# A change to a kernel

A Trainium2 kernel in raw Bass. Each change is traced through the code before it is run; then its result is given, and at the end why.

## The inputs

From the reference program:

~~~python
D_MODEL = 1024
BATCH = 1
SEQ = 512
DEPTH = 2
GRID_W = 64
CTX_LEN = 256
N_EVEN = (DEPTH + 1) // 2
N_ODD = DEPTH // 2
N_MOD = 6
ATT_WIDTH = D_MODEL // 2
HY_WIDTH = D_MODEL - ATT_WIDTH
ATT_V_DIM = 128
ATT_HEADS = ATT_WIDTH // ATT_V_DIM
ATT_QK_DIM = ATT_V_DIM // 2
Q_COLS = ATT_HEADS * 2 * ATT_QK_DIM
K_COLS = ATT_HEADS * 2 * ATT_QK_DIM
V_COLS = ATT_HEADS * ATT_V_DIM
KV_START = Q_COLS
HY_START = Q_COLS + K_COLS + V_COLS
HY_COLS = 3 * HY_WIDTH
IN_COLS = HY_START + HY_COLS
Q_BLOCK = 128
ROPE_BASE = 10000.0
HY_POS_EMB = 33
HY_FILTER_HIDDEN = 64
HY_SHORT_CONV = 3
HY_DECAY_TARGET = 1e-2
HY_FAST_DECAY_PCT = 0.3
HY_SLOW_DECAY_PCT = 1.5
HY_FILTER_STD = 0.005
POOL_WINDOWS = (2, 4, 8, 16)
POOL_GROUPS = len(POOL_WINDOWS)
POOL_GROUP_DIM = D_MODEL // POOL_GROUPS
D_FF = 4 * D_MODEL
NORM_EPS = 1e-6
SUBLN_EPS = 1e-5
LRU_WIDTH = D_MODEL
LRU_BLOCKS = 8
LRU_BLOCK_W = LRU_WIDTH // LRU_BLOCKS
CONV_W = 4
LRU_C = 8.0
MLA_HEADS = 8
QK_NOPE = 128
QK_ROPE = 64
def setup_inputs(seed=0):
    out = dict(first_inputs(seed))
    for name, value in second_inputs(seed + 1).items():
        if name != "x":
            out[name + "_2"] = value
    return out
def setup_inputs(seed=0):
    import zlib
    import numpy as np
    out = dict(_drawn_inputs(seed))
    spreads = {}
    factors = {'norm1_g': 3.292,
     'mix_b_out': 6.543,
     'lam_q1': 7.462,
     'lam_k1': 3.005,
     'lam_q2': 8.0,
     'lam_k2': 6.724,
     'subln_g': 5.003,
     'hy_conv_b': 8.0,
     'hy_pos_b1': 8.0,
     'hy_freq1': 8.0,
     'hy_pos_b2': 7.807,
     'hy_freq2': 8.0,
     'pool_scale': 4.847,
     'conv_b_2': 4.994,
     'lru_ba_2': 47.095,
     'lru_bx_2': 21.934,
     'q_norm_g_2': 8.0,
     'kv_norm_g_2': 8.0,
     'final_norm_g_2': 26.456}
    for name, (base, spread) in spreads.items():
        noise = np.random.default_rng([zlib.crc32(name.encode()), seed]).standard_normal(out[name].shape)
        drawn = base * np.exp(spread * noise) if base else spread * noise
        out[name] = jnp.asarray(drawn.astype(out[name].dtype))
    for name, factor in factors.items():
        out[name] = (out[name] * factor).astype(out[name].dtype)
    return out
~~~

## The kernel

This version passes the check below. Parts that the changes do not touch are left out, as marked.

~~~python
import math
import numpy as np
import concourse.bass as bass
from concourse import mybir
D, T, C = 1024, 512, 256
P = 128
KD = D // P
FF = 4 * D
F2 = -(-8 * D // (3 * 256)) * 256
SLOT = 2048
RING = 3
ADA_COLS = 384
ADA_N = 6 * D // ADA_COLS
ADA_DEEP = 4
CTX_ADA_N = -(-2 * D // ADA_COLS)
MODS_N = 6 * D // P
LATE_AT = CTX_ADA_N * ADA_COLS // P
LATE_N = MODS_N - LATE_AT
# ... lines 19 to 53 left out
class Stage:
    def __init__(self, index, name, slots, kt, mt):
# ... lines 56 to 60 left out
        self.ada = {}
def make_stages():
# ... lines 63 to 71 left out
    columns = [(0, LATE_AT + n, n) for n in range(LATE_N)]
    late = [(i, s) for i in range(4) for s in range(stages[i].slots)]
    for (i, s), count in zip(late, (1, 1, 3, 3, 5, 5, 3, 3, 3, 2, 1)):
        stages[i].ada[s] = columns[:count]
        del columns[:count]
    assert not columns
    for n, first in enumerate((5, 9, 18)):
        section = [(st, s) for st in stages[first:first + 4] for s in range(st.slots)][1:-1]
        for i, (st, s) in enumerate(section):
            at, to = (MODS_N * j // len(section) for j in (i, i + 1))
            st.ada[s] = [(n + 1, m, LATE_N + n * MODS_N + m) for m in range(at, to)]
# ... lines 83 to 90 left out
        self.sem = ctx.enter_context(nc.semaphore(name))
        self.step, self.raised, self.seen = step, 0, {}
    def next(self, me, n=1):
# ... lines 94 to 99 left out
    def count(self, ins, sig):
        sig.raised += 1
        self.last = (sig, sig.raised)
        return ins
# ... lines 104 to 106 left out
def build(nc, a, out):
# ... lines 108 to 112 left out
    with ctx:
# ... lines 114 to 138 left out
        ring_f = place("ring_f32", [P, RING, 4, T], at=wh_at)
# ... lines 140 to 142 left out
        big = place("big", [P, 32, T])
        ada_at = cursor[0]
        ada_w = place("ada_w", [P, 2, D])
        cond_row = place("cond_row", [P, D])
# ... lines 147 to 163 left out
        gainc = place("gain_ctx", [P, 8])
        decay4 = place("lru_decay", [P, 16])
        cols = place("cols", [P, 32])
        sp = place("softplus", [P, 3, 16])
        shift_acc = place("shift_acc", [P, 2 * P])
        shift_out = place("shift_out", [P, 2])
        warm = place("warm", [P, 1])
        eps12 = place("eps12", [P, 1])
        eps_ones = place("eps_ones", [P, P])
        hid_h = place("hidden_hi", [P, 16, T], f32r, at=big_at)
        hid_l = place("hidden_lo", [P, 16, T], f32r, at=big_at + 4 * 16 * T)
        ch = place("ctx_hi", [P, KD, C], f32r, at=small_at)
        cz = place("ctx_mod", [P, KD, C], at=small_at + 4 * KD * C)
        cl = place("ctx_lo", [P, KD, C], f32r, at=small_at + 4 * KD * C)
        lamp, eps6, eps5, lame, neglam, postg = (cols[:, 0:2], cols[:, 2:3], cols[:, 3:4], cols[:, 4:6],
                                                 cols[:, 6:7], cols[:, 7:8])
        fb = cols[:, 8:10]
        sums, rsum = cols[:, 16:20], cols[:, 20:24]
        negmax = cols[:, 12:16]
        q_bias = cols[:, 24:28]
        ps = ctx.enter_context(nc.psum_tensor("psum", [P, 8, T], f32))
        def B(i, n=T):
            return ps[:, i, 0:n]
        def V(name, j=0, n=1, p=P):
            return vec[0:p, VEC[name][0] + j:VEC[name][0] + j + n]
        signals = {}
        def S(name, step=1):
            if name not in signals:
                signals[name] = Signal(nc, ctx, name, step)
            return signals[name]
        def L(name):
            return S(name, 16)
        w_loaded = [L("w_loaded%d" % r) for r in range(RING)]
        w_hi_ready, w_split = S("w_hi_ready"), S("w_split")
        slots = [(st, s) for st in stages for s in range(st.slots)]
        taken, hid_hi_ready = S("taken"), S("hid_hi_ready")
        slot_done = S("slot_done")
# ... lines 201 to 207 stand in the diff
        ada_used, ada_cols, ada_read = S("ada_used"), S("ada_cols"), S("ada_read")
        mixed, mlp1, mlp2 = stages[0:5], stages[5:9], stages[9:13]
        apart = (0, 1, mixed[4].slot0, mixed[4].slot0 + 1)
        hybrid = [stages[13:22], stages[22:31]]
        sites = [Site(n, *x) for n, x in enumerate((
            (mlp1[0], (0, 24), True), (mlp2[0], (1, 24), False),
            (hybrid[0][0], (0, 0), False), (hybrid[0][5], (0, 24), True),
            (hybrid[1][0], (1, 0), False), (hybrid[1][5], (1, 24), True)))]
        site_of = {x.g0: x for x in sites}
        merged = sites[2]
        x_used, scaled = S("x_used"), S("scaled")
        part_squared, part_hi = S("part_squared"), S("part_hi")
        sum_added = S("sum_added")
        alone_h, alone_l = hid_h[:, 8:16, :], hid_l[:, 8:16, :]
        def unscaled(site):
            return (alone_h, alone_l) if site.apart else (xh, xl)
        first_sum, first_root = staging[:, 0, :], small[:, 4, :]
        engines = {n: Engine(nc, ctx, n) for n in ("sync", "scalar", "tensor", "vector", "gpsimd")}
        KT1 = big[:, 4:10, :].rearrange("p a t -> p (a t)").rearrange("p (h n) -> p h n", h=HEADS1)
        def four(x):
            return x.rearrange("p a t -> p (a t)").rearrange("p (t n) -> p t n", t=4)
        QK2 = ([small[:, 0, :], small[:, 1, :], small[:, 2, :], small[:, 3, :], rstd[:]],
               [big[:, 19 + n, :] for n in range(5)])
        V2 = (four(staging), four(big[:, 28:30, :]))
        first_norms = {T: (t1[:], rstd[:]), C: (big[:, 31, 0:C], staging[:, 0, 0:C])}
        tanh_of = (big[:, 28, :], staging[:, 0, :])
        latent2 = staging[:, 1, :]
        exp_rows = (big[:, 30, :], big[:, 31, :], sq[:, 0, :])
        steps2 = 4 * HEADS2
        w_q = extra[:, 4:6, :].rearrange("p a t -> p (a t)")[:, 0:768].rearrange("p (k n) -> p k n", k=2)
        w_k, w_v = extra[:, 5, 256:512], shift_acc[:, :]
        ahead = {2: (0, 1), 3: (2, 3), 4: (4, 5), 5: (6, 7), 6: (8,)}
        LRU_W = small[:, 0:4, :].rearrange("p a t -> p (a t)").rearrange("p (g n) -> p g n", g=16)
        steps1 = [(hd, q) for hd in range(HEADS1) for q in range(T // P)]
        def rows1(n):
            e = big[:, 24:27, :] if n % 2 == 0 else extra[:, 0:3, :]
            return e.rearrange("p a t -> p (a t)")[:, 0:KEYS1]
        other1 = extra[:, 3:6, :].rearrange("p a t -> p (a t)")[:, 0:KEYS1]
        ring_in = [raw[:, r, :].rearrange("p (a t) -> p a t", a=4) for r in range(RING)]
        decay, dft_in, dft_back = ring_in
        u_cols, u_spec = ring_f[:, 0], (ring_f[:, 1], ring_f[:, 2])
        taps_diff = xz[:, 4:8, :]
# ... lines 250 to 263 stand in the diff
            return uses1[2 * n:2 * n + 2] if 2 * n < len(uses1) else (None, None)
        for n, (hd, q) in enumerate(steps1):
            for name in (*fill_of(n), ("osum", hd - 1) if hd and q == 1 else None):
                if name:
                    fill_at[name] = len(fill_at) + 1
        fill_at["osum", HEADS1 - 1] = len(fill_at) + 1
        pads = small[:, 0:5, :].rearrange("p a t -> p (a t)")[:, 0:4 * (T + 2 * PAD)].rearrange("p (b n) -> p b n", b=4)
        block = ctx.enter_context(nc.Block())
        @block.sync
        def _(eng):
            me = engines["sync"]
            me.e = eng
            def load(dst, src, sig):
                me.count(eng.dma_start(dst, src).then_inc(L(sig).sem, 16), L(sig))
            def load_first_ada(n):
                b = n % ADA_DEEP
                if n >= ADA_DEEP:
                    eng.wait_ge(ada_cols.sem, n - ADA_DEEP + 1)
                for half in range(2):
                    eng.dma_start(first_w[:, b, half, :], a["ada_first"][2 * n + half]).then_inc(first_loaded[b].sem, 16)
            def load_slot(st, s):
                g = st.slot0 + s
                if g >= RING:
                    eng.wait_ge(slot_done.sem, g - RING + 1)
                eng.dma_start(raw[:, g % RING, 0:st.floats], a["w%d" % st.index][s]).then_inc(w_loaded[g % RING].sem, 16)
            def load_stage(st, first=0):
                for s in range(first, st.slots):
                    load_slot(st, s)
            load(vec[:], a["vec"], "vec_loaded")
            load_first_ada(0)
            for half in range(2):
                k4 = slice(4 * half, 4 * half + 4)
                load(h[:, k4, :], a["xT"].rearrange("(k p) t -> p k t", p=P)[:, k4, :], "x_loaded%d" % half)
            load(big[:, 0:4, :].rearrange("p a (b t) -> p (a b) t", t=C),
                 a["ctxT"].rearrange("(k p) t -> p k t", p=P), "ctx_loaded")
            for n in range(1, ADA_DEEP):
                load_first_ada(n)
# ... lines 301 to 306 left out
            load(cond_row[:], a["c_row"], "row_loaded")
# ... lines 308 to 332 left out
            load(cond_row[:], a["c_row"], "row_loaded")
# ... lines 334 to 344 left out
            eng.wait_ge(ada_read.sem, LATE_N + MODS_N)
            load(cond_row[:], a["c2_row"], "row_loaded")
            load(big[:, 8:12, :], a["pool_inv"].rearrange("g p t -> p g t"), "pool_loaded")
            load(big[:, 12:16, :], a["pool_w"].rearrange("p (a n) -> p a n", a=4), "pool_loaded")
            for st in mlp2:
                load_stage(st, 2 if st is mlp2[0] else 0)
            for l in range(2):
                load_slot(hybrid[l][0], 0)
                load_slot(hybrid[l][0], 1)
                load_slot(hybrid[l][0], 2)
                load(small[:, 0:4, :], a["lru_w"][l].rearrange("p (a n) -> p a n", a=4), "lru_loaded")
                for st in hybrid[l][:4]:
                    load_stage(st, 3 if st is hybrid[l][0] else 0)
                load_slot(hybrid[l][4], 0)
                load_slot(hybrid[l][4], 1)
                for pair in range(HEADS2 // 2):
                    if pair:
                        eng.wait_ge(S("proj_out").sem, 9 * (4 * l + pair))
                    load(w_q, a["w_uq"][l, pair].rearrange("k p n -> p k n"), "proj_loaded")
                    load(w_k, a["w_ukv"][l, pair, :, 0:256], "proj_loaded")
                    load(w_v, a["w_ukv"][l, pair, :, 256:512], "proj_loaded")
                load_stage(hybrid[l][4], 2)
                if l == 0:
                    eng.wait_ge(S("values2").sem, HEADS2)
                    load(cond_row[:], a["c2_row"], "row_loaded")
                for st in hybrid[l][5:]:
                    load_stage(st)
            for k in range(KD):
                eng.wait_ge(S("out_ready").sem, k + 1)
                load(out[k * P:(k + 1) * P, :], h[:, k, :], "stored")
            eng.wait_ge(L("stored").sem, 16 * (KD))
        @block.gpsimd
        def _(eng):
            me = engines["gpsimd"]
            me.e = eng
            g = nc.gpsimd
            def load_columns(stages):
                for st in stages:
                    for s in range(st.slots):
                        for layer, m, n in st.ada.get(s, ()):
                            if n in (0, LATE_N):
# ... lines 386 to 394 stand in the diff
                odd = odd_parts["u", part, f]
                me.count(g.tensor_tensor(plus, minus, odd, ALU.add).then_inc(me.done.sem, 1), me.done)
                eng.wait_ge(*me.own())
# ... lines 398 to 405 stand in the diff
        def _(eng):
            me = engines["tensor"]
            me.e = eng
            mm = nc.tensor.matmul
            def banks_free(g):
                st, s = slots[g]
                if g in site_of:
                    eng.wait_ge(scaled.sem, 2 * site_of[g].index + 2)
                elif st.takes:
                    eng.wait_ge(taken.sem, st.taken0 + (s + 1) * st.takes)
                else:
                    eng.wait_ge(evacuated.sem, st.evac0 + (s + 1) * st.outs)
            def three(o, w_h, w_l, x_h, x_l, first, last):
                mm(o, w_h, x_h, start=first, stop=False)
                mm(o, w_h, x_l, start=False, stop=False)
                return mm(o, w_l, x_h, start=False, stop=last)
            def slot(st, s, x_h, x_l, wait_k=None, x_read=None, order=None):
                g = st.slot0 + s
                r, b = g % 2, g % RING
                eng.wait_ge(w_split.sem, g + 1)
                if g >= 2:
                    banks_free(g - 2)
                if st.name == "v":
                    for o in range(KEYS1 // P):
                        dst = ps[:, 2 * r + (0, 1, 4)[o // 2], (o % 2) * 256:(o % 2) * 256 + 256]
                        for k in range(st.kt):
                            w = slice(k * 256, k * 256 + 256)
                            t = slice(o * P, o * P + P) if o < 4 else slice((o - 4) * P, (o - 3) * P)
                            t_h, t_l = (x_h[:, k, t], x_l[:, k, t]) if o < 4 else (ch[:, k, t], cl[:, k, t])
                            ins = three(dst, t_h, t_l, wh[:, b, w], wl[:, b, w], k == 0, k == st.kt - 1)
                else:
                    order = order or range(st.kt)
                    for k in order:
                        if wait_k:
                            wait_k(k)
                        for m in range(st.mt):
                            w = slice((k * st.mt + m) * P, (k * st.mt + m + 1) * P)
# ... lines 443 to 524 left out
            eng.wait_ge(L("ident_loaded").sem, L("ident_loaded").next(me))
# ... lines 526 to 544 left out
            def filter_layer(n):
                fill_free()
                if n == 0:
                    eng.wait_ge(L("filter_loaded").sem, L("filter_loaded").next(me, 4))
# ... lines 549 to 551 left out
                else:
                    eng.wait_ge(S("sines").sem, 1)
                    for r in range(2):
                        rows = slice(64 * r, 64 * r + 64)
                        ins = mm(ps[rows, 7, 0:256], small[rows, 6, 64:128], hidden1[rows, :],
                                 start=True, stop=True, tile_position=(64 * r, 64 * r))
                filled(ins)
            def taps(t, half):
                fill_free()
                if t == 0 and half == 0:
                    eng.wait_ge(L("filter_w_loaded").sem, L("filter_w_loaded").next(me, 2))
                    eng.wait_ge(S("sines").sem, 2)
                rows = slice(64 * (t // 2), 64 * (t // 2) + 64)
                filled(mm(B(7), hidden2[rows, t % 2 * P:(t % 2 + 1) * P], filter_w[rows, half, :], start=True, stop=True))
            def spectrum(of, part, f, odd):
                fill_free()
                if of == "u":
                    if (part, f, odd) == (0, 0, 0):
                        eng.wait_ge(L("dft_loaded").sem, L("dft_loaded").next(me))
                    src = u_cols
                else:
                    eng.wait_ge(S("taps_used").sem, 4)
                    src = taps_diff if part else taps_sum
                at = 256 * part + f * P
                for t in (2 * odd, 2 * odd + 1):
                    ins = mm(B(7), dft_in[:, t, at:at + P], src[:, t, :], start=t % 2 == 0, stop=t % 2 == 1)
                filled(ins)
            def fill(use):
                if use is None:
                    return
                if use[0] == "angle":
# ... lines 583 to 587 left out
            def back(j):
                if j == 0:
                    eng.wait_ge(S("product_ready").sem, 2)
                    eng.wait_ge(L("dft_back_loaded").sem, L("dft_back_loaded").next(me))
                    eng.wait_ge(S("exp1").sem, 2 * len(steps1))
                    eng.wait_ge(S("turned1").sem, len(steps1))
                for odd in range(2):
                    at = slice(256 * odd, 256 * odd + 256)
                    for i in range(4):
                        f, part = i // 2, i % 2
                        ins = mm(ps[:, 2 + j, at], k_spec[part][2 * f + odd][:, j * P:(j + 1) * P], dft_back[:, i, at],
# ... lines 599 to 633 left out
            eng.wait_ge(L("pool_loaded").sem, L("pool_loaded").next(me, 2))
# ... lines 635 to 644 left out
            for l in range(2):
                products(hybrid[l][0], xh, xl)
                eng.wait_ge(L("lru_loaded").sem, L("lru_loaded").next(me))
# ... lines 648 to 665 left out
                def proj2(pair, o):
                    if o == 0:
                        eng.wait_ge(L("proj_loaded").sem, L("proj_loaded").next(me, 3))
# ... lines 669 to 729 left out
        def _(eng):
# ... lines 731 to 733 left out
            def first_squares(tiles, n, at, loaded):
                for k, x in enumerate(tiles):
                    if k in loaded:
                        eng.wait_ge(L(loaded[k]).sem, 16)
# ... lines 738 to 753 left out
            def row_sigmoid(n):
                eng.wait_ge(L("row_loaded").sem, 16 * n)
                act(ada_w[:, 0, :], cond_row[:], ACT.Sigmoid).then_inc(S("row_sigmoid").sem, 1)
# ... lines 757 to 825 left out
            def angle_sine(st, s):
                if st is mlp1[1] and s in (2, 4):
                    eng.wait_ge(S("angles2").sem, S("angles2").next(me))
                    at = small[:, 5 if s == 2 else 6, :]
                    me.count(act(at, at, ACT.Sin).then_inc(S("sines2").sem, 1), S("sines2"))
# ... lines 831 to 863 left out
            eng.wait_ge(L("vec_loaded").sem, L("vec_loaded").next(me))
# ... lines 865 to 895 left out
            stage(mixed[2], lambda s, o, r, dst: act(
                dst[:, 0:256], ps[:, 2 * r + (0, 1, 4)[o // 2], (o % 2) * 256:(o % 2) * 256 + 256], ACT.Copy))
            def hyena_in(s, o, r, dst):
                j = 2 * s + o
                act(big[:, 16 + j if j < 8 else 20 + j, :], B(2 * r + o), ident_f, bias=conv_b1[:, j:j + 1], scale=V("conv_w1", j))
                return act(dst, B(2 * r + o), ident_f, bias=V("mix_b_in", 12 + j))
            stage(mixed[3], hyena_in)
            def exps1(n, use=None):
                for c in range(2):
                    if c == 1:
                        fill(use)
                    eng.wait_ge(S("negmax1").sem, S("negmax1").next(me))
                    if c == 0:
                        eng.wait_ge(S("turns1").sem, max(0, n - 1))
                        dst = rows1(n)
                    else:
                        eng.wait_ge(S("weights1").sem, max(0, n))
                        dst = other1
                    me.count(act(dst, ps[:, 2 * c:2 * c + 2, :].rearrange("p a t -> p (a t)")[:, 0:KEYS1],
                                         ACT.Exp, bias=negmax[:, 2 * (n % 2) + c:2 * (n % 2) + c + 1],
                                         accum_out=sums[:, 2 * (n % 2) + c:2 * (n % 2) + c + 1]).then_inc(S("exp1").sem, 1), S("exp1"))
                    eng.wait_ge(*me.own())
            def osq1(hd):
                eng.wait_ge(S("values1").sem, hd + 1)
                me.count(act(sq[:, 0, :], B(6), ACT.Square).then_inc(S("osq1").sem, 1), S("osq1"))
                eng.wait_ge(*me.own())
            def oroot1(hd):
                eng.wait_ge(S("fill_out").sem, fill_at["osum", hd])
                eng.wait_ge(S("root_used").sem, S("root_ready").raised)
                me.count(act(rstd[:], B(7), ACT.Ln, bias=eps5, scale=1.0 / P).then_inc(S("fill_read").sem, 1), S("fill_read"))
                eng.wait_ge(S("fill_read").sem, fill_at["osum", hd])
                me.count(act(rstd[:], rstd[:], ACT.Exp, scale=-0.5).then_inc(S("root_ready").sem, 1), S("root_ready"))
                eng.wait_ge(*me.own())
            def fill(use):
                if use is None or use[0] in ("angle", "tap"):
                    return
                eng.wait_ge(S("fill_out").sem, fill_at[use])
# ... lines 933 to 945 stand in the diff
            def sine(n):
                eng.wait_ge(S("angles").sem, n + 1)
                act((hidden1, hidden2)[n], ring_f[:, 2, 1, 0:256], ACT.Sin).then_inc(S("sines").sem, 1)
            exps1(0)
            for j in range(4):
                eng.wait_ge(S("u_turns").sem, j + 1)
                act(u_cols[:, :, j * P:(j + 1) * P], B(4 + j).rearrange("p (t n) -> p t n", n=P), ACT.Copy).then_inc(S("u_turned").sem, 1)
            for n, (hd, q) in enumerate(steps1):
                if n + 1 < len(steps1):
                    exps1(n + 1, fill_of(n)[0])
                eng.wait_ge(S("turns1").sem, n + 1)
                if q == 0:
                    eng.wait_ge(S("values1").sem, max(0, hd))
                me.count(act(small[:, 0:6, q * P:(q + 1) * P],
                                        ps[:, 4:6, :].rearrange("p a t -> p (a t)")[:, 0:KEYS1].rearrange("p (j t) -> p j t", t=P),
                                        ACT.Copy).then_inc(S("turned1").sem, 1), S("turned1"))
                eng.wait_ge(*me.own())
                if hd and q == 0:
                    osq1(hd - 1)
                fill(fill_of(n)[1])
                if n in (0, 2):
                    sine(n // 2)
                if hd and q == 1:
                    oroot1(hd - 1)
                if n == len(steps1) - 2:
                    eng.wait_ge(S("filter_sums").sem, 4)
                    split_hi(mixed[4].slot0)
            osq1(HEADS1 - 1)
            oroot1(HEADS1 - 1)
            eng.wait_ge(S("product_ready").sem, 2)
            split_hi(mixed[4].slot0 + 1)
            bias_out = V("mix_b_out", 0, 8)
            row_sigmoid(2)
            ready_root()
            for s in range(mixed[4].slots):
                evacuate(mixed[4], s, lambda s, o, r, dst: act(dst, B(2 * r + o), ident_f, bias=bias_out[:, 2 * s + o:2 * s + o + 1]))
                for m in (2 * s, 2 * s + 1):
                    eng.wait_ge(staging_used.sem, mixed[4].staged0 + m + 1)
                    tile_part(m, sites[0])
            scaled_his(sites[0])
            mlp(mlp1)
            root()
            for k in range(KD):
# ... lines 989 to 996 left out
            for l in range(2):
# ... lines 998 to 1052 left out
                def exps2(n):
# ... lines 1054 to 1057 left out
                    act(exp_rows[c][:, 0:keys], B(2 + c, keys), ACT.Exp, bias=negmax[:, c:c + 1],
                        accum_out=sums[:, c:c + 1]).then_inc(S("exp2").sem, 1)
# ... lines 1060 to 1085 left out
        def _(eng):
# ... lines 1087 to 1196 left out
                eng.wait_ge(*me.own())
                me.count(v.scalar_tensor_tensor(dst, scratch, -TWO_PI_MID, dst, ALU.mult, ALU.add).then_inc(me.done.sem, 1), me.done)
                eng.wait_ge(*me.own())
                me.count(v.scalar_tensor_tensor(dst, scratch, -TWO_PI_LO, dst, ALU.mult, ALU.add).then_inc(me.done.sem, 1), me.done)
                eng.wait_ge(*me.own())
                if turn:
                    me.count(v.tensor_scalar(dst, dst, turn * 2 * math.pi, None, ALU.add).then_inc(me.done.sem, 1), me.done)
                    eng.wait_ge(*me.own())
                return v.tensor_scalar(dst, dst, SIN_MAX, -SIN_MAX, ALU.min, ALU.max)
            def split_lo(g):
                st = slots[g][0]
                r, n = g % RING, st.floats
                eng.wait_ge(w_hi_ready.sem, g + 1)
                v.tensor_tensor(wl[:, r, 0:n], raw[:, r, 0:n], wh[:, r, 0:n].bitcast(f32), ALU.subtract).then_inc(w_split.sem, 1)
            def split_ahead(st, s):
                g = st.slot0 + s + 2
                if g in site_of:
                    shift_products(site_of[g])
                if g < len(slots) and g not in apart and g - 2 not in site_of:
                    split_lo(g)
            def staged(st, s, o, fn):
                if o == 0:
                    split_ahead(st, s)
                q = st.staged0 + s * st.outs + o
                eng.wait_ge(evacuated.sem, st.evac0 + s * st.outs + o + 1)
                fn(staging[:, q % 2, :], q)
                eng.wait_ge(staging_used.sem, q + 1)
            def used(ins, q, wait=False):
                ins.then_inc(staging_used.sem, 1)
                me.last = (staging_used, q + 1)
                if wait:
                    eng.wait_ge(staging_used.sem, q + 1)
            def row_silu(n):
                eng.wait_ge(S("row_sigmoid").sem, n)
                me.count(v.tensor_tensor(cond_row[:], cond_row[:], ada_w[:, 0, :], ALU.mult).then_inc(S("row_made").sem, 1), S("row_made"))
                eng.wait_ge(*me.own())
            def modulation(st, s):
# ... lines 1234 to 1242 stand in the diff
                if st is mlp1[1] and s == 1:
                    eng.wait_ge(L("pos2_loaded").sem, L("pos2_loaded").next(me))
                    me.count(v.tensor_copy(sq[:, 0, :], small[:, 4, :].bitcast(i32)).then_inc(me.done.sem, 1), me.done)
                    eng.wait_ge(*me.own())
                    me.count(v.tensor_scalar(small[:, 7, :], sq[:, 0, :], 0.0, None, ALU.is_equal).then_inc(me.done.sem, 1), me.done)
                    eng.wait_ge(*me.own())
                    me.count(v.tensor_scalar(sq[:, 0, :], sq[:, 0, :], V("inv_freq"), None, ALU.mult).then_inc(me.done.sem, 1), me.done)
                    eng.wait_ge(*me.own())
                    me.count(reduce_angle(small[:, 5, :], sq[:, 0, :], 0.25, t1[:]).then_inc(S("angles2").sem, 1), S("angles2"))
                    eng.wait_ge(*me.own())
                if st is mlp1[1] and s == 3:
                    me.count(reduce_angle(small[:, 6, :], sq[:, 0, :], 0, t1[:]).then_inc(S("angles2").sem, 1), S("angles2"))
                    eng.wait_ge(*me.own())
                if st is mlp1[1] and s == 5:
                    eng.wait_ge(S("sines2").sem, S("sines2").next(me, 2))
                    me.count(v.tensor_scalar(small[:, 6, :], small[:, 6, :], V("rope_sign"), None, ALU.mult).then_inc(me.done.sem, 1), me.done)
                    eng.wait_ge(*me.own())
            def mlp(section, gate, next_gain, site=None):
                buf, col = gate
                for st in section:
                    if st is section[-1]:
                        next_gain()
                    for s in range(st.slots):
                        g, r = st.slot0 + s, (st.slot0 + s) % 2
                        split_ahead(st, s)
                        if st.name == "up":
                            for o in range(2):
                                q, k = st.staged0 + 2 * s + o, 2 * s + o
                                eng.wait_ge(evacuated.sem, st.evac0 + 2 * s + o + 1)
                                used(v.tensor_tensor(t1[:], staging[:, q % 2, :], staging[:, q % 2, :], ALU.mult), q, wait=True)
                                eng.wait_ge(hid_hi_ready.sem, hid_hi_ready.next(me))
                                me.count(v.tensor_tensor(hid_l[:, k, :], t1[:], hid_h[:, k, :].bitcast(f32), ALU.subtract).then_inc(x_ready.sem, 1), x_ready)
                                eng.wait_ge(*me.own())
                        elif st.name == "gateup":
                            eng.wait_ge(evacuated.sem, st.evac0 + s + 1)
                            if g in site_of:
                                ins = v.scalar_tensor_tensor(t1[:], sq[:, 1, :], shift_out[:, 1:2], staging[:, s % 2, :],
# ... lines 1280 to 1346 left out
            eng.wait_ge(L("vec_loaded").sem, L("vec_loaded").next(me))
# ... lines 1348 to 1418 left out
            eng.wait_ge(L("rope1_loaded").sem, L("rope1_loaded").next(me))
            eng.wait_ge(L("vbias_loaded").sem, L("vbias_loaded").next(me))
# ... lines 1421 to 1445 left out
                    eng.wait_ge(*me.own())
            for s in range(6):
                for o in range(2):
                    j = 2 * s + o
                    dst = big[:, 16 + j if j < 8 else 20 + j, :]
                    if j == 11:
                        max1(0)
                    def conv(x, q):
                        me.count(v.scalar_tensor_tensor(dst[:, 1:T], x[:, 0:T - 1], V("conv_w0", j), dst[:, 1:T], ALU.mult, ALU.add).then_inc(me.done.sem, 1), me.done)
                        eng.wait_ge(*me.own())
                        used(v.scalar_tensor_tensor(dst[:, 0:T - 1], x[:, 1:T], V("conv_w2", j), dst[:, 0:T - 1],
                                                    ALU.mult, ALU.add), q, wait=True)
                        if j >= 8:
                            me.count(v.tensor_tensor(big[:, 12 + j, :], big[:, 12 + j, :], dst, ALU.mult).then_inc(me.done.sem, 1), me.done)
                            eng.wait_ge(*me.own())
                    staged(mixed[3], s, o, conv)
                modulation(mixed[3], s)
            me.count(v.tensor_copy(cols[:, 29:30], cols[:, 30:31]).then_inc(S("proj1_ready").sem, 1), S("proj1_ready"))
            eng.wait_ge(*me.own())
            def combine1(n):
                at = 2 * (n % 2)
                eng.wait_ge(S("exp1").sem, S("exp1").next(me, 2))
                me.count(v.reciprocal(rsum[:, at:at + 2], sums[:, at:at + 2]).then_inc(me.done.sem, 1), me.done)
                eng.wait_ge(*me.own())
                me.count(v.tensor_tensor(rsum[:, at + 1:at + 2], rsum[:, at + 1:at + 2], neglam, ALU.mult).then_inc(me.done.sem, 1), me.done)
                eng.wait_ge(*me.own())
                me.count(v.tensor_scalar(rows1(n), rows1(n), rsum[:, at:at + 1], None, ALU.mult).then_inc(me.done.sem, 1), me.done)
                eng.wait_ge(*me.own())
                me.count(v.scalar_tensor_tensor(rows1(n), other1, rsum[:, at + 1:at + 2], rows1(n),
                                                            ALU.mult, ALU.add).then_inc(S("weights1").sem, 1), S("weights1"))
                eng.wait_ge(*me.own())
            def head1(hd):
                me.count(v.scalar_tensor_tensor(t1[:], B(6), postg, rstd[:], ALU.mult, ALU.mult).then_inc(S("root_used").sem, 1), S("root_used"))
                eng.wait_ge(*me.own())
                me.count(v.tensor_copy(xh[:, hd, :], t1[:]).then_inc(S("head1").sem, 1), S("head1"))
                eng.wait_ge(*me.own())
                me.count(v.tensor_tensor(xl[:, hd, :], t1[:], xh[:, hd, :].bitcast(f32), ALU.subtract).then_inc(x_ready.sem, 1), x_ready)
                eng.wait_ge(*me.own())
            def filter_angle(n):
                eng.wait_ge(S("fill_out").sem, fill_at["angle", n])
                x, angle, turns = (ring_f[:, 2, r, 0:256] for r in range(3))
                v.tensor_scalar(x, B(7, 256), V("freq%d" % (n + 1)), fb[:, n:n + 1],
                                ALU.mult, ALU.add).then_inc(S("fill_read").sem, 1)
                eng.wait_ge(S("fill_read").sem, fill_at["angle", n])
                me.count(reduce_angle(angle, x, 0, turns).then_inc(S("angles").sem, 1), S("angles"))
                eng.wait_ge(*me.own())
            def tap_rows(t, half):
                eng.wait_ge(S("fill_out").sem, fill_at["tap", t, half])
                if t == 0 and half == 0:
                    eng.wait_ge(L("decay_loaded").sem, L("decay_loaded").next(me))
                to = t1[:] if half else sq[:, 1, :]
                v.tensor_tensor(to, B(7), decay[:, t, :], ALU.mult).then_inc(S("fill_read").sem, 1)
                eng.wait_ge(S("fill_read").sem, fill_at["tap", t, half])
                if half:
                    if t == 0:
                        me.count(v.memset(t1[0:1, :], 0.0).then_inc(me.done.sem, 1), me.done)
                        eng.wait_ge(*me.own())
                    me.count(v.tensor_tensor(taps_sum[:, t, :], sq[:, 1, :], t1[:], ALU.add).then_inc(me.done.sem, 1), me.done)
                    me.count(v.tensor_tensor(taps_diff[:, t, :], sq[:, 1, :], t1[:], ALU.subtract).then_inc(S("taps_used").sem, 1), S("taps_used"))
                    eng.wait_ge(*me.own())
            def filter_sums(part, f):
                eng.wait_ge(S("fill_read").sem, fill_at["k", part, f, 1])
                plus, minus = (k_spec[part][2 * f + i] for i in range(2))
                odd = odd_parts["k", part, f]
                me.count(v.tensor_tensor(plus, minus, odd, ALU.add).then_inc(me.done.sem, 1), me.done)
                eng.wait_ge(*me.own())
# ... lines 1512 to 1518 stand in the diff
                me.count(v.tensor_tensor(sq[:, 1, :], us, kr, ALU.mult).then_inc(me.done.sem, 1), me.done)
                eng.wait_ge(*me.own())
                me.count(v.tensor_tensor(us, ur, ks, ALU.mult).then_inc(me.done.sem, 1), me.done)
                eng.wait_ge(*me.own())
                me.count(v.tensor_tensor(ur, ur, kr, ALU.mult).then_inc(me.done.sem, 1), me.done)
                eng.wait_ge(*me.own())
                me.count(v.tensor_tensor(us, us, sq[:, 1, :], ALU.add).then_inc(me.done.sem, 1), me.done)
                me.count(v.tensor_tensor(ur, ur, t1[:], ALU.subtract).then_inc(me.done.sem, 1), me.done)
                eng.wait_ge(*me.own())
            def times(f):
                for part in range(2):
                    plus, minus = u_spec[part][:, 2 * f, :], u_spec[part][:, 2 * f + 1, :]
                    me.count(v.tensor_tensor(k_spec[part][2 * f], plus, minus, ALU.add).then_inc(me.done.sem, 1), me.done)
                    done = S("product_ready") if part else me.done
                    me.count(v.tensor_tensor(k_spec[part][2 * f + 1], plus, minus, ALU.subtract).then_inc(done.sem, 1), done)
                eng.wait_ge(*me.own())
            def fill(use):
                if use and use[0] == "tap":
                    tap_rows(use[1], use[2])
                elif use and use[0] == "angle":
                    filter_angle(use[1])
            combine1(0)
            for n, (hd, q) in enumerate(steps1):
                if n + 1 < len(steps1):
                    max1(n + 1, (0,))
                fill(fill_of(n)[0])
                if n + 1 < len(steps1):
                    max1(n + 1, (1,))
                if hd and q == 2:
                    inverse_root()
                if hd and q == 3:
                    head1(hd - 1)
                if n + 1 < len(steps1):
                    combine1(n + 1)
                fill(fill_of(n)[1])
                for what in BEHIND.get(n, ()):
                    if what[0] == "sums":
                        filter_sums(what[1], what[2])
                    elif what[0] == "product":
                        product(what[1], what[2])
                    else:
                        times(what[1])
# ... lines 1561 to 1577 left out
            eng.wait_ge(ada_read.sem, LATE_N)
            gains(gain[:, :], mods[:, 0, 32:40], V("norm2_g0", 0, 8))
            row_silu(2)
            eng.wait_ge(L("ident_loaded").sem, 16)
            eng.wait_ge(L("causal_loaded").sem, 16)
# ... lines 1583 to 1588 left out
            def pool_gains():
                eng.wait_ge(ada_read.sem, LATE_N + 16)
# ... lines 1591 to 1595 left out
            eng.wait_ge(ada_read.sem, LATE_N + MODS_N)
# ... lines 1597 to 1599 left out
            eng.wait_ge(L("pool_loaded").sem, L("pool_loaded").next(me, 2))
# ... lines 1601 to 1641 left out
            def merged_gains():
                eng.wait_ge(ada_read.sem, LATE_N + MODS_N + 16)
# ... lines 1644 to 1647 left out
            for l in range(2):
                eng.wait_ge(ada_read.sem, LATE_N + (2 + l) * MODS_N)
# ... lines 1650 to 1725 left out
                def weights2(n):
                    q, c = n % 4, n % 3
                    eng.wait_ge(S("exp2").sem, n + 1)
                    me.count(v.reciprocal(rsum[:, c:c + 1], sums[:, c:c + 1]).then_inc(me.done.sem, 1), me.done)
# ... lines 1730 to 1761 left out
                def lru_gains():
                    eng.wait_ge(ada_read.sem, LATE_N + 2 * MODS_N + 16)
# ... lines 1764 to 1778 left out
def layouts(i):
# ... lines 1780 to 1785 left out
    for n in range(2):
        v.update({"ada_b%d" % n: i["ada_b"][n], "ada_b%d" % (n + 2): i["b_ada_2"][n],
# ... lines 1788 to 1800 left out
    f["vec"] = np.ascontiguousarray(np.concatenate([packed[k] for k, _ in _WIDTHS], 1))
# ... lines 1802 to 1806 left out
    for n in range(4):
        w = (i["ada_w"] if n < 2 else i["w_ada_2"])[n % 2]
        if n == 0:
            first = w.reshape(2, 4, P, ADA_N, ADA_COLS).transpose(3, 0, 2, 1, 4).reshape(2 * ADA_N, P, 4 * ADA_COLS)
            f["ada_first"] = np.ascontiguousarray(first[:2 * CTX_ADA_N])
            w = w[:, LATE_AT * P:]
        f["ada%d" % n] = np.ascontiguousarray(w.T.reshape(-1, P, D))
# ... lines 1814 to 1882 left out
~~~

## The check

Each version is built for the chip and then run in the instruction-level simulator with its race detector on. The run must end, and the outputs must be finite and agree with the reference within bounds. A version can fail by a data race, a semaphore race, a deadlock, NaN or inf, wrong values, a read of memory that it has not written, or a refusal by the build. The simulator fills memory that was never written with NaN and refuses most reads of bytes that still belong to an earlier tile.

## Change 1, to the kernel above

~~~diff
--- before.py
+++ after.py
@@ -201,7 +201,14 @@
         evacuated = S("evacuated")
         staging_used = S("staging_used")
         x_ready = S("x_ready")
-        ada_loaded = [L("ada_loaded0"), L("ada_loaded1")]
+        ada_loaded = [L("ada_loaded0"), L("ada_loaded1"), L("ada_loaded2")]
+        ada_third = big[:, 26:28, :].rearrange("p a t -> p (a t)")
+        def ada_place(n):
+            if n < LATE_N:
+                b, nth = n % 3, n // 3 + 1
+            else:
+                b, nth = n % 2, LATE_N // 3 + (n - LATE_N) // 2 + 1
+            return ada_third if b == 2 else ada_w[:, b, :], ada_loaded[b], nth
         first_rows = first_home[:, :, :]
         first_loaded = [L("first_loaded%d" % b) for b in range(ADA_DEEP)]
         first_w = big[:, 4:28, :].rearrange("p a t -> p (a t)").rearrange("p (b h n) -> p b h n", b=ADA_DEEP, h=2)
@@ -250,14 +257,14 @@
         hidden1, hidden2 = big[:, 27, 0:256], big[:, 31, 0:256]
         filter_w = staging
         k_spec = ([small[:, 6, :], small[:, 7, :], staging[:, 0, :], staging[:, 1, :]], [big[:, 27 + f, :] for f in range(4)])
-        uses1 = [("angle", 0), ("u", 0, 0, 0), ("u", 0, 0, 1), ("u", 0, 1, 0), ("angle", 1), ("u", 0, 1, 1)]
-        uses1 += [("u", 1, f, odd) for f in range(2) for odd in range(2)]
+        uses1 = [("angle", 0), ("u", 0, 0, 0), ("u", 0, 0, 1), ("u", 1, 0, 0), ("angle", 1), ("u", 1, 0, 1)]
         uses1 += [("tap", t, half) for t in range(4) for half in range(2)]
-        uses1 += [("k", part, f, odd) for f in range(2) for part in range(2) for odd in range(2)]
+        uses1 += [(of, part, f, odd) for of, f in (("k", 0), ("u", 1), ("k", 1)) for part in range(2) for odd in range(2)]
         odd_parts = {("u", part, f): big[:, 28 + f, :] for part in range(2) for f in range(2)}
-        odd_parts.update({("k", part, f): ring_f[:, 0, 2 * f + part] for part in range(2) for f in range(2)})
-        BEHIND = {9: [("sums", 0, 0)], 10: [("sums", 1, 0)], 11: [("product", 0, 0), ("sums", 0, 1)],
-                  12: [("product", 0, 1), ("sums", 1, 1)], 13: [("times", 0), ("product", 1, 0)], 14: [("product", 1, 1)],
+        odd_parts.update({("k", part, 0): big[:, 30 + part, :] for part in range(2)})
+        odd_parts.update({("k", part, 1): ring_f[:, 0, part] for part in range(2)})
+        BEHIND = {7: [("sums", 0, 0)], 8: [("sums", 1, 0)], 9: [("product", 0, 0)], 10: [("product", 0, 1)],
+                  11: [("times", 0), ("sums", 0, 1)], 12: [("sums", 1, 1)], 13: [("product", 1, 0)], 14: [("product", 1, 1)],
                   15: [("times", 1)]}
         fill_at = {}
         def fill_of(n):
@@ -386,9 +393,10 @@
                                 eng.wait_ge(S("row_made").sem, 1 if n == 0 else 2)
                             if n == LATE_N + 2 * MODS_N:
                                 eng.wait_ge(S("values2").sem, HEADS2)
-                            if n >= 2:
-                                eng.wait_ge(ada_read.sem, n - 1)
-                            eng.dma_start(ada_w[:, n % 2, :], a["ada%d" % layer][m - LATE_AT if layer == 0 else m]).then_inc(ada_loaded[n % 2].sem, 16)
+                            if n >= 3:
+                                eng.wait_ge(ada_read.sem, n - 2 if n < LATE_N else n - 1)
+                            place_of_n, loaded, _ = ada_place(n)
+                            eng.dma_start(place_of_n, a["ada%d" % layer][m - LATE_AT if layer == 0 else m]).then_inc(loaded.sem, 16)
             def mirrored(part, f):
                 eng.wait_ge(S("fill_read").sem, fill_at["u", part, f, 1])
                 plus, minus = (u_spec[part][:, 2 * f + i, :] for i in range(2))
@@ -398,8 +406,8 @@
                 me.count(g.tensor_tensor(minus, minus, odd, ALU.subtract).then_inc(S("mirrored").sem, 1), S("mirrored"))
                 eng.wait_ge(*me.own())
             load_columns(mixed)
-            for part in range(2):
-                for f in range(2):
+            for f in range(2):
+                for part in range(2):
                     mirrored(part, f)
             load_columns(stages[5:])
         @block.tensor
@@ -933,13 +941,15 @@
                 of, part, f, odd = use
                 if odd:
                     if of == "u" and part:
-                        eng.wait_ge(S("mirrored").sem, f + 1)
+                        eng.wait_ge(S("mirrored").sem, 2 * f + 1)
                     dst = odd_parts[of, part, f]
                 elif of == "u":
                     dst = u_spec[part][:, 2 * f + 1, :]
                 else:
-                    if (part, f) == (0, 0):
-                        eng.wait_ge(S("mirrored").sem, 4)
+                    if part == 0:
+                        eng.wait_ge(S("mirrored").sem, 2 * f + 2)
+                    if (part, f) == (1, 1):
+                        eng.wait_ge(S("filter_sums").sem, 2)
                     dst = k_spec[part][2 * f + 1]
                 act(dst, B(7), ACT.Copy).then_inc(S("fill_read").sem, 1)
                 eng.wait_ge(S("fill_read").sem, fill_at[use])
@@ -1234,9 +1244,9 @@
                 for layer, m, n in st.ada.get(s, []):
                     if layer >= 2 and m == 0:
                         eng.wait_ge(L("row_loaded").sem, 16 * (layer + 1))
-                    b = n % 2
-                    eng.wait_ge(ada_loaded[b].sem, 16 * (n // 2 + 1))
-                    me.count(v.tensor_tensor_reduce(ada_w[:, b, :], ada_w[:, b, :], cond_row[:], 1.0, V("ada_b%d" % layer, m),
+                    at_n, loaded, nth = ada_place(n)
+                    eng.wait_ge(loaded.sem, 16 * nth)
+                    me.count(v.tensor_tensor_reduce(at_n, at_n, cond_row[:], 1.0, V("ada_b%d" % layer, m),
                                                     ALU.mult, ALU.add, mods[:, layer % 2, m:m + 1]).then_inc(ada_read.sem, 1), ada_read)
                     eng.wait_ge(*me.own())
             def rotary2(st, s):
@@ -1512,7 +1522,7 @@
                 me.count(v.tensor_tensor(minus, minus, odd, ALU.subtract).then_inc(S("filter_sums").sem, 1), S("filter_sums"))
                 eng.wait_ge(*me.own())
             def product(f, mirror):
-                eng.wait_ge(S("mirrored").sem, 4)
+                eng.wait_ge(S("mirrored").sem, 2 * f + 2)
                 i = 2 * f + mirror
                 ur, us, kr, ks = u_spec[0][:, i, :], u_spec[1][:, i, :], k_spec[0][i], k_spec[1][i]
                 me.count(v.tensor_tensor(t1[:], us, ks, ALU.mult).then_inc(me.done.sem, 1), me.done)
~~~

### Trace

1. Hunks in diff order.
 - Hunk 1: a third `ada_loaded` semaphore, `ada_third = big[:, 26:28, :]`, and `ada_place(n)`.
 - Hunk 2: `uses1` is reordered, the odd parts of `k` move to `big` 30, 31 and `ring_f[:, 0, part]`, and `BEHIND` is rescheduled.
 - Hunk 3: gpsimd column loads use three places, with new `ada_read` waits.
 - Hunk 4: `mirrored` runs f outer, part inner.
 - Hunk 5: the scalar `fill` gets new `mirrored` and `filter_sums` values.
 - Hunk 6: vector `modulation` uses `ada_place`.
 - Hunk 7: `product` waits `2 * f + 2`.

2. Column counts. CTX_ADA_N = ceil(2048/384) = 6, LATE_AT = 6*384/128 = 18, MODS_N = 48, LATE_N = 30. For n = 0, 1, 2 the places are 0, 1, third, with nth = 1. For n = 27, 28, 29 nth = 10. For n = 30 the place is 0 and nth = 10 + 0 + 1 = 11; for n = 31 the place is 1 and nth = 11. The counts continue without a gap.

3. Reuse waits. Load n = 3 waits `ada_read` >= 1, so column 0 has been read. Load 29 waits 27, so column 26 has been read. Load 30 waits 29, and place 0 last held column 27, whose read makes 28. Load 31 waits 30, and place 1 last held column 28. Each semaphore has one load in flight, so no wait can be met by another load's increments. This closes.

4. Does `ada_third` meet other users of `big` 26 and 27? `hyena_in` writes 16..23 and 28..31, so not those rows. `rows1(0)` is only the first `KEYS1` = T + C = 768 columns of `big[:, 24:27]` flattened, which end in row 25, written by `exps1(0)` after `negmax1`. Column 29 is read at hyena slot 4 (counts 1,1,3,3,5,5,3,3,3,2,1), and vector reaches `max1(0)` at j = 11 in slot 5, after that read's `me.own()` wait. So that write is ordered. At the front, `first_w` buffer 3 is `big` 22..27; load n = 2 follows `row_made` >= 1 through n = 0 on the same queue, but where the first `row_silu` sits relative to the reads of buffer 3 is in lines left out.

5. The fill order by hand, `fill_of(n)` = `uses1[2n:2n+2]`:
 - n = 0: angle 0, u(0,0,0)
 - n = 1: u(0,0,1), u(1,0,0)
 - n = 2: angle 1, u(1,0,1)
 - n = 3..6: taps
 - n = 7, 8: k f = 0
 - n = 9, 10: u f = 1
 - n = 11, 12: k f = 1

 The total is 6 + 8 + 12 = 26, as before. `BEHIND` 7 and 8 sum what n = 7 and 8 filled, 9 and 10 multiply f = 0, 11 does `times(0)` and sums (0,1), and 12 does (1,1). Every entry follows its fills.

6. The new odd parts. k(0,0,1) lands in `big` 30, which is also `k_spec[1][3]`, the destination of k(1,1,0). The line `eng.wait_ge(S("filter_sums").sem, 2)` at (1,1) holds that write until sums (0,0) and (1,0) have read. k(1,0,1) lands in `big` 31, which is `hidden2`. All tap matmuls precede it, and scalar waits `fill_out` for a later matmul; the Trainium skill's TensorE page says matmuls complete in program order. `ring_f[:, 0, part]` overlays `u_cols`, whose last reader is u(1,1,1) at n = 10, before k f = 1. These close.

7. The `mirrored` counts. The order is (0,0), (1,0), (0,1), (1,1). u(1,0,1) waits 1 before overwriting `big` 28, and u(1,1,1) waits 3 before overwriting `big` 29. k(0,0,0) waits 2, and k(1,0,0) then writes `big` 28 (`k_spec[1][1]`) safely. k(0,1,0) waits 4, and sums (1,1) writes `big` 29 after it. `product(0, ·)` waits 2. No cycle appears: gpsimd waits only `fill_read` of earlier fills.

8. The moved u(1,0,0): where does it write, and who else uses those bytes at n = 1 and 2? Its destination is `u_spec[part][:, 2 * f + 1, :]` with part 1, f 0. Since `u_spec` is `(ring_f[:, 1], ring_f[:, 2])`, that is `ring_f[:, 2, 1, :]`. The angle scratch is `x, angle, turns = (ring_f[:, 2, r, 0:256] for r in range(3))`, so `angle` is `ring_f[:, 2, 1, 0:256]`. The two overlap.

9. Timing of the overlap. In the old list every part 1 spectrum came after angle 1 (index 4), the first at n = 3, behind `sine(1)` on scalar. Now u(1,0,0) is index 3, and `filter_angle(1)` at n = 2 writes over its first 256 columns in each partition. The vector write follows through `fill_out` for angle 1; the body of `fill_free` is left out, but bank 7 is shared and serial. So half of that spectrum row becomes angle data before `mirrored(1, 0)` reads `minus`. The values are certainly destroyed.

10. Is there also an unordered pair? Scalar at n = 2 runs `exps1(3, angle 1)`, then `fill` of u(1,0,1), whose act increments `fill_read`, and only then `sine(1)`: `act((hidden1, hidden2)[n], ring_f[:, 2, 1, 0:256], ACT.Sin)`. Gpsimd's `mirrored(1, 0)` waits `eng.wait_ge(S("fill_read").sem, fill_at["u", part, f, 1])`, the value that u(1,0,1) raises. It then writes `plus` = `ring_f[:, 2, 0]` and `minus` = `ring_f[:, 2, 1]` through `g.tensor_tensor(minus, minus, odd, ALU.subtract)`.

11. What could order these two? Gpsimd waits nothing from `sines`, and its wait is already met before `sine(1)` issues. In the other direction, `sine(1)` waits `angles` >= 2, raised by vector, and the scalar's own `fill_read`; neither comes from `mirrored(1, 0)`. The `mirrored` >= 1 wait before u(1,0,1) covers (0,0) only. The pair is a gpsimd write against a scalar read of `ring_f[:, 2, 1, 0:256]`, with nothing between.

12. Vector's angle writes against `mirrored(1, 0)`: `max1(3, (1,))` comes after `filter_angle(1)` on vector, and `exps1(3)` with c = 1 waits `negmax1` before scalar reaches u(1,0,1). So those writes are ordered before gpsimd. The race lies between `sine(1)` and `mirrored(1, 0)` alone. The Trainium skill's overview says engines run in parallel and synchronize only through semaphores, so nothing implicit helps.

13. Remaining places. `product` and `tap_rows` share `t1` and `sq[:, 1, :]` on vector only, and no tap follows n = 6. `filter_w` is `staging`, dead before the sums of f = 1 write it. Operands stay in SBUF for gpsimd, and no shape changes in `ada_place`: `big[:, 26:28]` flattened is 1024 columns, as D requires.

14. Weighing. Two faults share one cause, the early u(1,0,0): a sure overwrite that would end as wrong outputs, and the unordered pair of step 11. The race detector should report the pair during the run, at n = 2, before outputs are compared. The unseen start of `ada_third` could only add an earlier race of the same kind. The forecast is a data race, with wrong values as the second choice.

Verdict before the run: it fails with a data race (chance of passing: 4 in 100).

### Result

The version failed with a data race.

~~~text
RaceCondition: Single-core race (core 0)
WRITE(ring_f32_58) without proper synchronization with prior op READ(ring_f32_58) which is Activation instruction #128, but this WRITE is only synchronized with Activation instructions through #127.
Prior Instruction I-12366 : ACT Activation wait:S[angles]>=2 out=[dt.float32@big_60_set+15872:[[16384, 128], [1, 256]]] in=[dt.float32@ring_f32_58_set+4608:[[6144, 128], [1, 256]], 0, 1, 0] func=ActivationFunctionType.Sin  update:S[sines]++1
Current Instruction I-643 :  PL TensorTensor wait:S[gpsimd_done]>=2 out=[dt.float32@ring_f32_58_set+4608:[[6144, 128], [1, 512]]] in=[dt.float32@ring_f32_58_set+4608:[[6144, 128], [1, 512]], dt.float32@big_60_set+14336:[[16384, 128], [1, 512]]] op=AluOpType.subtract  update:S[mirrored]++1
~~~

## Trying a fix

Steps 8 to 11 found this fault. The write I-643, the Pool subtract on ring_f32 from byte 4608, is `minus` of `mirrored(1, 0)`; the unordered read I-12366, Activation #128 waiting `angles` >= 2, is `sine(1)`. One repair is to finish the angle scratch before u(1,0,0) fills that row.

~~~diff
--- before.py
+++ after.py
@@ -258,5 +258,5 @@
         filter_w = staging
         k_spec = ([small[:, 6, :], small[:, 7, :], staging[:, 0, :], staging[:, 1, :]], [big[:, 27 + f, :] for f in range(4)])
-        uses1 = [("angle", 0), ("u", 0, 0, 0), ("u", 0, 0, 1), ("u", 1, 0, 0), ("angle", 1), ("u", 1, 0, 1)]
+        uses1 = [("angle", 0), ("u", 0, 0, 0), ("u", 0, 0, 1), ("angle", 1), ("u", 1, 0, 0), ("u", 1, 0, 1)]
         uses1 += [("tap", t, half) for t in range(4) for half in range(2)]
         uses1 += [(of, part, f, odd) for of, f in (("k", 0), ("u", 1), ("k", 1)) for part in range(2) for odd in range(2)]
@@ -974,6 +974,6 @@
                     osq1(hd - 1)
                 fill(fill_of(n)[1])
-                if n in (0, 2):
-                    sine(n // 2)
+                if n in (0, 1):
+                    sine(n)
                 if hd and q == 1:
                     oroot1(hd - 1)
~~~

Angle 1 and `sine(1)` now belong to n = 1. Scalar writes u(1,0,0) at n = 2, after the own wait of a later exponential, and u(1,0,1) raises `fill_read` after the sine, so `mirrored(1, 0)` is ordered behind it and the spectrum row survives. The new risk is the earlier scalar wait on vector; vector needs only `exp1` counts already raised. Left-out waits on `fill_at`, or a fault in the later fills, remain the smaller danger. Chance of passing: 86 in 100.

The patched version passed the check.

The run confirms that the race is gone and the outputs agree, in the simulator; the patched version was not run on a chip. It cures both the overwrite and the race, and no run tested either hunk alone. It gives up one place of u(1,0,0)'s early start. The cause's "from byte 4608" is false: the offset counts elements, in rows of 6144. The forecast's "vector needs only `exp1` counts" is false: `filter_angle(1)` also waits `fill_out`, which tensor raises under a schedule partly left out.

## Why change 1 failed

The rule that decides the case is in the Trainium skill's big-picture page: engines run in parallel and synchronize only through semaphores, so gpsimd may write over bytes that scalar still reads unless a wait covers that read. Before the change, u(1,0,0) and u(1,0,1) stood at indices 6 and 7, filled at n = 3, after `sine(1)` on scalar. The `fill_read` value that released `mirrored(1, 0)` therefore covered the sine as well, and the angle scratch was dead before the spectrum reached its row. A chip would be harmed (not run): the overwrite by `filter_angle(1)` is in the code, whatever the timing of the race.

The trace in hindsight. The forecast was right. Steps 8, 10 and 11 decided it.

Step 7 is false in "gpsimd waits only `fill_read` of earlier fills": `mirrored` also waits `me.own()`, and the preceding `load_columns(mixed)` waits `row_made` and `ada_read`. The verdict does not depend on it.

Step 4 places column 29 in slot 4 from stage slot counts that are left out, and leaves the start of `ada_third` open; step 9 leans on the unprinted `fill_free`, step 12 on the unprinted `max1`. The patched version keeps `ada_third`, which settles that doubt for the simulator. Step 14 is false in giving both faults one cause, the early u(1,0,0): that move makes the overwrite, but the race comes from the early u(1,0,1), whose `fill_read` increment releases `mirrored(1, 0)` and in the failing version precedes `sine(1)` on scalar. The patched version mends the first by the order of `uses1` and the second by the earlier `sine(1)`.

To carry over. When a change reorders a list of uses, look up for each moved entry which scratch shares its destination bytes. Check that the scratch's last write and last read come before the entry fills those bytes, and that some wait of the next engine to overwrite them covers that last read.
